# A change to a kernel

A Trainium2 kernel in raw Bass. Each change is traced through the code before it is run; then its result is given, and at the end why.

## The inputs

From the reference program:

~~~python
D_MODEL = 1024
BATCH = 1
SEQ = 256
DEPTH = 2
N_MIXERS = 2
HEAD_DIM = 64
N_HEADS = D_MODEL // HEAD_DIM
ATTN_WIDTH = N_HEADS * HEAD_DIM
ROPE_THETA = 10000.0
NORM_EPS = 1e-6
NSA_KV_HEADS = 2
NSA_GROUP = N_HEADS // NSA_KV_HEADS
NSA_KV_WIDTH = NSA_KV_HEADS * HEAD_DIM
NSA_BRANCHES = 3
CMP_LEN = 32
CMP_STRIDE = 16
CMP_HIDDEN = 256
SLC_LEN = 64
SLC_TOP = 16
WIN_LEN = 512
NSA_IN = ATTN_WIDTH + 6 * NSA_KV_WIDTH + ATTN_WIDTH + NSA_BRANCHES * N_HEADS
SLC_Q_BLOCK = 32
WIN_Q_BLOCK = 128
DIL_PATTERNS = ((128, 1), (512, 4), (2048, 16))
DIL_GROUP_HEADS = (N_HEADS - 2 * (N_HEADS // 3), N_HEADS // 3, N_HEADS // 3)
DIL_IN = 4 * ATTN_WIDTH
DIL_Q_BLOCK = 32
CHUNK = 64
Q_BLOCK = 128
NEG_INF = -1e30
LN_EPS = 1e-5
RMS_EPS = 1e-6
MLA_HEADS = 8
MLA_Q_RANK = 384
MLA_KV_RANK = 256
MLA_NOPE = 64
MLA_ROPE = 32
MLA_V = 64
SWA_HEADS = 8
SWA_KV_HEADS = 2
SWA_WINDOW = 128
SWA_LEFT_CHUNKS = SWA_WINDOW // CHUNK
FOX_HEADS = 8
CK_HEADS = 8
CK_LEFT_CHUNKS = 8
def setup_inputs(seed=0):
    out = dict(first_inputs(seed))
    for name, value in second_inputs(seed + 1).items():
        if name != "x":
            out[name + "_2"] = value
    return out
def setup_inputs(seed=0):
    import zlib
    import numpy as np
    out = dict(_drawn_inputs(seed))
    spreads = {}
    factors = {'norm_g': 4.83,
     'ada_b': 4.11,
     'nsa_pe_k': 8.0,
     'nsa_pe_v': 8.0,
     'nsa_ck_w1': 3.87,
     'nsa_ck_w2': 3.81,
     'ab_q_norm_2': 8.0,
     'ab_kv_norm_2': 8.0,
     'ab_sinks_2': 8.0,
     'cd_rel_bias_2': 7.991}
    for name, (base, spread) in spreads.items():
        noise = np.random.default_rng([zlib.crc32(name.encode()), seed]).standard_normal(out[name].shape)
        drawn = base * np.exp(spread * noise) if base else spread * noise
        out[name] = jnp.asarray(drawn.astype(out[name].dtype))
    for name, factor in factors.items():
        out[name] = (out[name] * factor).astype(out[name].dtype)
    return out
~~~

## The kernel

This version passes the check below. Parts that the changes do not touch are left out, as marked.

~~~python
from contextlib import ExitStack
import numpy as np
import concourse.bass as bass
from concourse import mybir
P = 128
D = 1024
T = 256
NT = T // P
KT = D // P
H = 16
DH = 64
HALF = DH // 2
# ... lines 13 to 19 left out
NSA_C, NSA_W = 8, 358
DIL_C, DIL_W, DIL_K = 8, 512, KT // 2
AB_C, AB_W = 4, 360
CD_C, CD_W = 10, 308
OUT_C, OUT_W, OUT_K = 4, 512, KT // 2
# ... lines 25 to 28 left out
NCMP = 15
# ... lines 30 to 32 left out
SCALE = DH ** -0.5
MLA_SCALE = 96 ** -0.5
SW = 3 * P
FOXW = DH + 2
VW = DH + 1
VP = DH + 2
# ... lines 39 to 43 left out
TAB = {}
# ... lines 45 to 54 left out
        self.eng, self.own, self.n, self.turns = eng, own, {}, None
    def mark(self, ins, sem):
        ins.then_inc(sem, 1)
        self.n[sem.name] = self.n.get(sem.name, 0) + 1
    def done(self, ins, sem=None):
        sem = self.own if sem is None else sem
        self.mark(ins, sem)
        self.eng.wait_ge(sem, self.n[sem.name] + (0 if self.turns is None else self.turns * self.per[sem.name]))
    def enter(self, turns, per):
        self.turns, self.per = turns, {k.name: v for k, v in per.items()}
# ... lines 65 to 67 left out
        self.turns = None
# ... lines 69 to 74 left out
def over(ap, axis, n):
    a = ap.unsqueeze(axis)
    shape = list(a.shape)
    shape[axis] = n
    return a.broadcast_to(shape)
def two_stacks(nc, a, out):
    with ExitStack() as ctx:
        def sem(name):
            return ctx.enter_context(nc.semaphore(name))
        def stage(name, names):
            return Signals(ctx, nc, name, names)
        at_byte = [-(-nc.sbuf_base // 32) * 32]
        place = {}
        def sb(name, shape, dt=F32, over=None, skip=0):
            size = -(-4 * int(np.prod(shape[1:])) // 32) * 32
            if over is None:
                place[name] = at_byte[0]
                at_byte[0] += size
                assert at_byte[0] <= nc.sbuf_top, (name, at_byte[0], nc.sbuf_top)
            else:
                place[name] = place[over] + skip
            return nc.alloc_sbuf_tensor_at(name, list(shape), dt, offset=place[name])
        x = sb("x", [P, NT, D])
        tok = sb("tok", [P, NT, D])
        rotk = sb("rotk", [P, NT, D])
        hTh = sb("hTh", [P, KT, T], F32R)
        u = sb("u", [P, NT, 4 * D])
        qT = sb("qT", [P, 8, T])
        kT = sb("kT", [P, 8, T])
        q2T = sb("q2T", [P, 8, T])
# ... lines 105 to 107 left out
        scr = sb("scr", [P, 4, SW + 2])
        probT = sb("probT", [P, 4, SW])
# ... lines 110 to 112 left out
        act = sb("act", [P, 2, T], over="u", skip=4 * 2 * T)
        acth = sb("acth", [P, 2, T], F32R, over="u", skip=8 * 2 * T)
        actl = sb("actl", [P, 2, T], F32R, over="u", skip=12 * 2 * T)
# ... lines 116 to 121 stand in the diff
        tab = sb("tab", [P, TAB_W])
        mod0 = sb("mod0", [P, 3 * D])
        cTh = sb("cTh", [P, 5, T], F32R, over="mod0")
        cTl = sb("cTl", [P, 5, T], F32R, over="mod0", skip=4 * 5 * T)
        bias8 = sb("bias8", [P, 8 * SW])
        vec = sb("vec", [P, 2, D])
        small = sb("small", [P, 384 + 256 + 8 + 8 + KT])
        cb = sb("cb", [P, KT, 32])
        tmp = sb("tmp", [P, 2, 512])
        negmax = sb("negmax", [P, H, 2])
        den = sb("den", [P, H, 2])
        rden = sb("rden", [P, 2 * H, 2])
        gate = sb("gate", [P, NT, 48])
# ... lines 135 to 152 left out
        negsink = sb("negsink", [P, 8])
        G = [ctx.enter_context(nc.psum_tensor(f"G{i}", [P, 512], F32)) for i in range(4)]
        S = [ctx.enter_context(nc.psum_tensor(f"S{i}", [P, 512], F32)) for i in range(2)]
        TB = [ctx.enter_context(nc.psum_tensor(f"T{i}", [P, 512], F32)) for i in range(2)]
        SB = [S, G[0:2]]
        def out_bank(name, p):
            return 3 if p == len(att_jobs[name]) // 2 - 2 else 2
        def att_out(name, j):
            return G[out_bank(name, j // 2)][:, (j % 2) * 256:(j % 2) * 256 + NT * VW].rearrange("p (t d) -> p t d", t=NT)
# ... lines 162 to 167 stand in the diff
        ident = table("ident")
        cos = table("cos").rearrange("p (t d) -> p t d", t=NT)
# ... lines 170 to 175 left out
        sinks, forget = small[:, 640:648], small[:, 648:656]
# ... lines 177 to 190 left out
        hi_done, lo_done = sem("hi_done"), sem("lo_done")
        used = sem("used")
# ... lines 193 to 206 left out
        woven = stage("woven", "turned taken")
        out_ready, shared_ready, item_done = sem("out_ready"), sem("shared_ready"), sem("item_done")
# ... lines 209 to 219 stand in the diff
            return item - (2 if name in APART and item > 1 else 0)
        def item_parts(name, item):
            return item_part(name, item) + (2 if item == 3 else 1)
        first, n_items = {}, 0
        split0, part0 = {}, {}
# ... lines 225 to 247 left out
        def out_high(item):
            half = OUT_K * OUT_W // 2
            if item == 1:
                return [whi[0][:, 2 * half:3 * half], wlo[0][:, 2 * half:3 * half]]
            part = (whi[0], None, whi[1], out_hi3)[item]
            return [part[:, 0:half], part[:, half:2 * half]]
        def out_low(item):
            half = OUT_K * OUT_W // 2
            part = (wlo[0], out_lo1, wlo[1], out_lo3)[item]
            return [part[:, 0:half], part[:, half:2 * half]]
        def out_tile(parts, k):
            return parts[k // 2][:, (k % 2) * OUT_W:(k % 2 + 1) * OUT_W]
        OUT_BANK = ((0, 1), (3, 2))
# ... lines 261 to 270 left out
        def wait_landed(eng, n, more=0):
# ... lines 272 to 281 left out
        def split_done(name, item):
            return NSA_OUT_LOW + 2 * APART.index(name) + item + 1 + (1 if name == "cd_out" else 0)
# ... lines 284 to 327 left out
            dve.tensor_tensor(late_dst[c], late_dst[c], bank[:], ALU.add).then_inc(late["summed"], 1)
# ... lines 329 to 332 left out
        turns = {}
# ... lines 334 to 359 left out
        def turn_bank(name, g):
            if name in SHARED:
# ... lines 362 to 368 stand in the diff
        def turn_pe(pe, name, ready=None, tile=None, only=None):
            groups, _, t0, l0, split = turns[name]
# ... lines 371 to 381 left out
        def turn_act(act_, name, tile=None, only=None):
            groups, g0 = turns[name][0:2]
            for g, (srcs, takes) in of_tile(groups, tile) if only is None else ((only, groups[only]),):
                if name in SHARED and g % 2 == 1:
                    continue
                act_.wait_ge(turn["turned"], g0 + g + 1)
                for take in takes:
                    act_.copy(take[2], turn_src(name, g, take)).then_inc(turn["taken"], 1)
# ... lines 390 to 404 left out
            dve.tensor_copy(dst, G[3 - k % 2][rows[0]:rows[1], cols[0]:cols[1]].rearrange("p (n c) -> p n c", n=n)).then_inc(woven["taken"], 1)
        def turn_low(dve, name, tile=None, only=None):
            groups, _, t0, _, _ = turns[name]
            for g, (srcs, takes) in of_tile(groups, tile) if only is None else ((only, groups[only]),):
                dve.wait_ge(turn["taken"], t0 + g + 1)
                rows, cols, dst, n = takes[0]
                low = dst_low[name][g]
                dve.tensor_tensor(low, turn_src(name, g, takes[0]), dst.bitcast(F32), ALU.subtract).then_inc(turn["low"], 1)
        def rotate(tl, dst, src, c, s, n, half, t, scratch, ready=None):
# ... lines 414 to 424 left out
        def rows_to(dst, src, per=4, width=P, t_n=NT):
# ... lines 426 to 435 left out
        turn_full = rows_to(hTh, blocks_of(tok))
        turn_resid = rows_to(hTh, blocks_of(x))
# ... lines 438 to 444 stand in the diff
        def att_pe(pe, name, behind=None, after=None, bank_free=None, mid=None):
            jobs, b0 = att_jobs[name], att_base[name]
            pairs = len(jobs) // 2
            def turn_probs(j):
                pe.wait_ge(att["probs"], 2 * (b0 + j) + 2)
                if j >= 2:
                    pe.wait_ge(att["turned"], b0 + j - 1)
                for b in range(3):
                    ins = pe.transpose(TB[j % 2][:, b * P:(b + 1) * P], scr[:, j % 4, 1 + b * P:1 + (b + 1) * P], ident)
                ins.then_inc(att["turns"], 1)
            def times_v(j):
                v = jobs[j][2]
                pe.wait_ge(att["turned"], b0 + j + 1)
                o, pt = att_out(name, j), probT[:, j % 4, :]
                pe.matmul(o[:, 0, :], pt[:, 0:P], v[0], start=True, stop=True)
                pe.matmul(o[:, 1, :], pt[:, P:2 * P], v[0], start=True, stop=False)
                pe.matmul(o[:, 1, :], pt[:, 2 * P:SW], v[1], start=False, stop=True).then_inc(att["pv"], 1)
            for p in range(pairs + 2):
# ... lines 463 to 483 left out
                if p >= 2 and p != pairs:
                    if p >= 3:
                        pe.wait_ge(att["outs"], b0 // 2 + min(p, pairs) - 2)
                    for j in (2 * p - 4, 2 * p - 3):
# ... lines 488 to 495 stand in the diff
                for i in (2 * p, 2 * p + 1):
                    if i < n:
                        dve.wait_ge(att["scores"], b0 + i + 1)
                        if i >= 4:
                            dve.wait_ge(att["turns"], b0 + i - 3)
                        s, bank, bias, h = scr[:, i % 4, :], SB[p % 2][i % 2], bias_of(i), i % H
# ... lines 502 to 532 stand in the diff
                    act_.wait_ge(att["turns"], b0 + j + 1)
                    if j >= 4:
                        act_.wait_ge(att["pv"], b0 + j - 3)
                    act_.copy(probT[:, j % 4, :], TB[j % 2][:, 0:SW]).then_inc(att["turned"], 1)
            for p in range(n // 2 + 1):
                if p == n // 2 - 1:
                    copies(p)
                for i in (2 * p, 2 * p + 1):
                    if i < n:
# ... lines 542 to 544 left out
                        act_.activation(s[:, 1 + P:1 + SW], s[:, 1 + P:1 + SW], ACT.Exp, bias=negmax[:, h, 1:2],
                                        scale=-1.0).then_inc(att["probs"], 1)
                    if between is not None and i < n:
                        between(i)
# ... lines 549 to 558 stand in the diff
            return tile[(h % 2) * DH:(h % 2) * DH + DH, h // 2, :]
        def v_of(lo):
# ... lines 561 to 577 stand in the diff
        nsa_plain = rows_to(q2T, blocks_of(u[:, :, NSA_Q:NSA_Q + D]))
# ... lines 579 to 588 left out
        ab_c = rows_to(cTh, blocks_of(tok[:, :, 0:640]))
# ... lines 590 to 595 left out
        ab_rot = heads_first(rows_to(qT, blocks_of(qcat, 96), width=96)) + heads_first(rows_to(kT, blocks_of(kcat, 96), width=96))
        qaug = tok[:, :, 0:8 * FOXW]
        kaug = rotk[:, :, 0:8 * FOXW]
        cd_rot = heads_first(rows_to(qT, blocks_of(qaug, FOXW), width=FOXW)) + heads_first(rows_to(kT, blocks_of(kaug, FOXW), width=FOXW))
        woven_groups = {"dil": [dil_q[1], dil_q[3], dil_k[1], dil_k[3]],
                        "ab": rows_to(q2T, blocks_of(u[:, :, 672:1184])) + rows_to(q2T[:, 4:6, :], blocks_of(kswa)),
                        "cd": rows_to(q2T, blocks_of(u[:, :, 1544:2056])) + rows_to(q2T[:, 4:8, :], blocks_of(u[:, :, 2056:2568]))}
        woven0 = {"dil": 0, "ab": 4, "cd": 8}
# ... lines 604 to 611 stand in the diff
            plan_turn(name, groups, name in dst_low)
# ... lines 613 to 703 left out
        def _(pool):
# ... lines 705 to 718 left out
            def pitch_v(lo, n, src, ready):
                vx = v_pitched(lo, n)
                for t in range(NT):
                    pool.tensor_copy(vx[:, t, :, 0:DH], u[:, t, src:src + n * DH].rearrange("p (n d) -> p n d", n=n)).then_inc(ready, 1)
                pool.memset(vx[:, :, :, DH], 1.0).then_inc(ready, 1)
# ... lines 724 to 813 left out
            pool.wait_ge(bias8_free, 1)
# ... lines 815 to 826 stand in the diff
            load_vec(6)
# ... lines 828 to 831 left out
            for n, (lo, base) in enumerate(((0, P), (P, 0), (2 * P, P))):
                pool.wait_ge(ffn[0]["act_ready"], 7 + 3 * n)
                pool.dma_start(b8[:, :, lo:lo + P], bass.AP(tensor=rel_rows.tensor, offset=base + P - 1, ap=[[row - 1, P], [P * row, heads_n], [1, P]])).then_inc(ck_loaded, 16)
            half_w = KT * CD_W // 2
            pool.wait_ge(hi_done, part0["cd_in"] + 2)
# ... lines 837 to 850 stand in the diff
            load_vec(10)
# ... lines 852 to 857 left out
            pool.tensor_tensor(x[:, 0, 0:512], x[:, 0, 0:512], b_last[:, 0:512], ALU.add).then_inc(norm["half"], 1)
# ... lines 859 to 861 left out
        def _(pe):
# ... lines 863 to 992 left out
            def turn_half(i, first_, ready, value):
                pe.wait_ge(ready, value)
                for g in (first_, first_ + 1):
                    turn_pe(pe, f"o{i}", only=g)
            def project_out(i, name, half_ready, all_ready, next_turn, next_ready, early=True):
# ... lines 998 to 1047 left out
                item(3, 0, 3).then_inc(outp["full"], 1)
                item(1, 1, 4).then_inc(outp["full"], 1)
                pe.matmul(S[0][:, 0:P], ident, ident, start=True, stop=True).then_inc(used, 1)
# ... lines 1051 to 1056 stand in the diff
                return ready
            def first_products(c, t, half, k0=0, k1=KT // 2):
                pe.wait_ge(turn["low"], turns["h0"][3] + 2 * half + t + 1)
                pe.wait_ge(lo_done, part0["nsa_in"] + 2 * half + c + 1)
# ... lines 1061 to 1289 left out
            gemm("ab_in", proj["ab_in"], AB_C, AB_W, 0, "x0", norm_tiles(2), 8, between=latents_turn)
# ... lines 1291 to 1293 left out
            def latents_rotated(g):
                if g == 0:
                    pe.wait_ge(ab_s["rot_ready"], 1)
                    pe.wait_ge(ab_s["nope"], 2)
                if g == 4:
                    pe.wait_ge(ab_s["nope"], 4)
# ... lines 1300 to 1321 stand in the diff
            residual(0, 1, 12)
            first_gate_up("f0", ffn[0], 1)
# ... lines 1324 to 1326 left out
            turn_pe(pe, "x1", norm_tiles(6), 0)
# ... lines 1328 to 1335 left out
            gemm("cd_in", proj["cd_in"], CD_C, CD_W, 0, "x1", norm_tiles(6), behind=decay_behind)
            pe.wait_ge(cd_s["aug_ready"], 1)
            def banks_taken(g):
                if g == 4:
# ... lines 1340 to 1348 stand in the diff
            residual(1, 1, 16)
            first_gate_up("f1", ffn[1], 1)
            ffn_pe("ffn1", ffn[1])
        @block.scalar
        def _(sc_e):
            tl = Tally(sc_e, act_step)
# ... lines 1355 to 1456 left out
            def project_out(i, name, att_last):
                sc_e.wait_ge(att["scores"], att_base[att_last] + len(att_jobs[att_last]))
                high_out(name, 2)
                turn_act(sc_e, f"o{i}", only=2)
                turn_act(sc_e, f"o{i}", only=3)
                high_out(name, 3)
                if i == 0:
                    high("dil_in", 0, 0, DIL_K * DIL_W)
                elif i == 1:
# ... lines 1466 to 1471 stand in the diff
                        n = 2 * t + half
                        if n < 3:
                            sc_e.wait_ge(st["full"], n + 1)
# ... lines 1475 to 1691 left out
            for t in range(NT):
                sc_e.copy(qcat[:, t, :].rearrange("p (h d) -> p h d", h=8)[:, :, 0:DH],
                         u[:, t, 1536:2304].rearrange("p (h d) -> p h d", h=8)[:, :, 0:DH]).then_inc(ab_s["nope"], 1)
            def keys_nope(t):
                sc_e.wait_ge(proj["ukv"]["taken"], 2 * t + 2)
                sc_e.copy(kcat[:, t, :].rearrange("p (h d) -> p h d", h=8)[:, :, 0:DH],
# ... lines 1698 to 1711 stand in the diff
                sc_e.activation(fox[:, 1, :], fox[:, 1, :], ACT.Exp, scale=-1.0).then_inc(cd_s["f_exp"], 1)
                sc_e.wait_ge(cd_s["f_exp"], 1)
# ... lines 1714 to 1721 stand in the diff
            row_spread(1)
        @block.vector
        def _(dve):
            tl = Tally(dve, dve_step)
# ... lines 1726 to 1780 left out
            def layer_norm(i, g, b, pieces, t):
                moments([], t, pieces, True, EPS_LN)
# ... lines 1783 to 1792 stand in the diff
                    for j in range(2):
# ... lines 1794 to 1798 left out
            def low_out(name, item):
                n = first[name] + item
                part = part0[name] + item_part(name, item) + 1
                raw, hi, lo = ring[:, n % 2, 0:OUT_K * OUT_W], out_high(item), out_low(item)
                if item == 3:
                    for half in range(2):
                        at = half * OUT_K * OUT_W // 2
                        dve.wait_ge(hi_done, part + half)
                        TT(lo[half], raw[:, at:at + OUT_K * OUT_W // 2], hi[half].bitcast(F32), ALU.subtract).then_inc(lo_done, 1)
# ... lines 1808 to 1820 stand in the diff
                    dve.wait_ge(outp["full"], 4 * i + n + 1)
                    cols = slice(half * OUT_W, (half + 1) * OUT_W)
                    y, part = G[OUT_BANK[half][t]][:], x[:, t, cols]
                    if gatev is None:
                        done(STT(part, part, ALPHA, y, ALU.mult, ALU.add), outp["taken"])
                    else:
                        done(TT(tmp[:, n % 2, :], y, gatev[:, cols], ALU.mult), outp["taken"])
                        done(TT(part, part, tmp[:, n % 2, :], ALU.add), norm["resid"])
                    if gatev is None:
                        done(dve.bn_stats(bstat[:, t, half, :], part))
# ... lines 1831 to 1884 left out
            def ffn_out(i, n, g, b):
# ... lines 1886 to 1912 left out
                else:
# ... lines 1914 to 1920 left out
                    variance_of_last()
# ... lines 1922 to 1938 stand in the diff
            gain0 = next_vec()
# ... lines 1940 to 2005 left out
                done(dve.tensor_copy(vx[:, t, :, 0:DH].rearrange("p (b g) d -> p b g d", b=2), src), nsa_s["v_ready"])
# ... lines 2007 to 2237 left out
            for t in range(NT):
                rotate(tl, qcat[:, t, :].rearrange("p (h d) -> p h d", h=8)[:, :, DH:96],
                       u[:, t, 1536:2304].rearrange("p (h d) -> p h d", h=8)[:, :, DH:96], cos_m, sin_m, 8, 16, t, flat,
                       ab_s["rot_ready"] if t == 1 else None)
# ... lines 2242 to 2249 stand in the diff
                def between(half):
# ... lines 2251 to 2257 stand in the diff
            g6, b6 = next_vec(), next_vec()
# ... lines 2259 to 2285 left out
            dve.wait_ge(cd_s["cum"], 1)
            for t in range(NT):
                c = S[0][:, t * 8:(t + 1) * 8].unsqueeze(2)
                done(TS(qa[t][:, :, DH:DH + 1], c, 1.0 / SCALE, None, ALU.mult))
# ... lines 2290 to 2298 stand in the diff
            g8, b8 = next_vec(), next_vec()
            ffn_out(1, 8, g8, b8)
def shape_tables():
    f = np.float32
    tab = np.zeros((P, TAB_W), f)
    def put(name, v):
        lo, hi = TAB[name]
# ... lines 2306 to 2310 left out
    for half, c, s, inv in ((HALF, "cos", "sin", f(10000.0) ** (-np.arange(HALF, dtype=f) / f(HALF))),
                            (16, "cos_m", "sin_m", f(10000.0) ** (-np.arange(0, 32, 2, dtype=f) / f(32)))):
# ... lines 2313 to 2378 left out
~~~

## The check

Each version is built for the chip and then run in the instruction-level simulator with its race detector on. The run must end, and the outputs must be finite and agree with the reference within bounds. A version can fail by a data race, a semaphore race, a deadlock, NaN or inf, wrong values, a read of memory that it has not written, or a refusal by the build. The simulator fills memory that was never written with NaN and refuses most reads of bytes that still belong to an earlier tile.

## Change 1, to the kernel above

~~~diff
--- before.py
+++ after.py
@@ -116,6 +116,8 @@
         hT2 = sb("hT2", [P, KT, 2, T], F32R, over="u", skip=16 * 2 * T)
         gsum = sb("gsum", [P, 2, T], over="u", skip=16 * 2 * T + 8 * KT * T)
         oTl = sb("oTl", [P, OUT_K, T], F32R, over="q2T", skip=4 * OUT_K * T)
+        kTl = sb("kTl", [P, OUT_K, T], F32R, over="kT")
+        oT = sb("oT", [P, KT, T], over="tok")
         out_lo1 = sb("out_lo1", [P, OUT_K * OUT_W], F32R, over="rotk")
         out_hi3 = sb("out_hi3", [P, OUT_K * OUT_W], F32R, over="u")
         out_lo3 = sb("out_lo3", [P, OUT_K * OUT_W], F32R, over="u", skip=24576)
@@ -162,6 +164,10 @@
         def att_outs(name, p):
             both = G[out_bank(name, p)][:].rearrange("p (j w) -> p j w", j=2)[:, :, 0:NT * VW]
             return both.rearrange("p j (t d) -> p j t d", t=NT)
+        def column_bank(q):
+            return G[3 - q % 2]
+        def column_low(k):
+            return kTl[:, k, :] if k < OUT_K else oTl[:, k - OUT_K, :]
         def table(name):
             lo, hi = TAB[name]
             return tab[:, lo:hi]
@@ -209,11 +215,12 @@
         proj = {n: stage(n, "full taken") for n in ("nsa_in", "dil_in", "ab_in", "uq", "ukv", "cd_in")}
         outp = stage("outp", "full taken")
         ffn = [stage(f"ffn{i}", "gu_hi gu_lo dn_hi dn_lo gu_full gate_sum up_sum silu_done hidden high act_ready tiles alpha_set") for i in range(2)]
-        att = stage("att", "scores maxes probs turns turned pv outs")
+        att = stage("att", "scores maxes probs turns turned pv outs recips")
+        cols = stage("cols", "low last_cast last_low")
         nsa_s = stage("nsa", "pos_turned pos_taken cmp_copied cmp_sub cmp_summed kc_ready blocks hidden hidden_act hid_turned hid_taken hid8 kv_full kcT_ready vbd scored cmp_exp cmp_prob cmp_turned cmp_taken cmp_out cmp_added added rot_ready keys_ready gates_exp v_ready")
         dil_s = stage("dil", "rot_ready lse_in lse_out v_ready share gated")
-        ab_s = stage("ab", "c_ready nope rot_ready v_ready squared sink_in sink_exp")
-        cd_s = stage("cd", "f_in f_exp f_ln f_ready cum aug_ready v_ready")
+        ab_s = stage("ab", "c_ready nope rot_ready squared")
+        cd_s = stage("cd", "f_in f_exp f_ln f_ready cum aug_ready")
         APART = ("dil_out", "ab_out", "cd_out")
         OUTS = ("nsa_out",) + APART
         def item_part(name, item):
@@ -362,7 +369,7 @@
                 return banks_of(name)[g % len(banks_of(name))]
             if name in ("f0", "f1"):
                 return (TB[0], TB[1], S[1], TB[1])[g]
-            return (S + TB)[g] if name in ("o0", "o1", "o2", "o3", "ab_c") else TB[g % 2]
+            return (S + TB)[g] if name in ("o0", "o1", "ab_c") else TB[g % 2]
         def turn_src(name, g, take):
             rows, cols, dst, n = take
             return turn_bank(name, g)[rows[0]:rows[1], cols[0]:cols[1]].rearrange("p (n c) -> p n c", n=n)[:, :, P - dst.shape[2]:]
@@ -438,7 +445,7 @@
         turn_ffn = rows_to(hT2[:, :, 0, :], blocks_of(x))
         low_full = [takes[0][2] for _, takes in rows_to(hTl, blocks_of(tok))]
         dst_low = {name: low_full for name in ("h1", "x0", "x1")}
-        for name in ("o0", "o1", "o2", "o3"):
+        for name in ("o0", "o1"):
             dst_low[name] = [oTl[:, :, 0:P], oTl[:, :, P:T], low_full[1], low_full[3]]
         dst_low["h0"] = [low_full[g] for g in (0, 2, 1, 3)]
         dst_low["f0"] = dst_low["f1"] = [takes[0][2] for _, takes in rows_to(hT2[:, :, 1, :], blocks_of(x))]
@@ -488,8 +495,139 @@
                         times_v(j)
                 if after is not None:
                     after(p)
-        def att_dve(dve, tl, name, bias_of, scale_of, take, sink=None, between=None, behind=None):
-            done, TT = tl.done, dve.tensor_tensor
+        def columns_pe(pe, name, behind, tail):
+            jobs, b0 = att_jobs[name], att_base[name]
+            pairs = len(jobs) // 2
+            def scores(p):
+                if p >= 2:
+                    pe.wait_ge(att["maxes"], 2 * (b0 + 2 * (p - 1)))
+                two = [(jobs[2 * p + e][0], jobs[2 * p + e][1], SB[p % 2][e]) for e in range(2)]
+                for q, k, bank in two:
+                    pe.matmul(bank[:, 0:P], q[:, 0:P], k[:, 0:P], start=True, stop=True)
+                for q, k, bank in two:
+                    pe.matmul(bank[:, P:SW], q[:, P:T], k[:, 0:T], start=True, stop=True).then_inc(att["scores"], 1)
+            def turn_probs(j):
+                pe.wait_ge(att["probs"], 2 * (b0 + j) + 2)
+                if j >= 2:
+                    pe.wait_ge(att["turned"], b0 + j - 1)
+                for b in range(3):
+                    ins = pe.transpose(TB[j % 2][:, b * P:(b + 1) * P], scr[:, j % 4, 1 + b * P:1 + (b + 1) * P], ident)
+                ins.then_inc(att["turns"], 1)
+            def spread_sums(q):
+                pe.wait_ge(att["recips"], att_pairs[name] + q + 1)
+                if q >= 2:
+                    pe.wait_ge(att["outs"], b0 // 2 + q - 1)
+                for t in range(NT):
+                    for e in range(2):
+                        pe.transpose(column_bank(q)[e * DH:(e + 1) * DH, T + t * P:T + (t + 1) * P],
+                                     rden[:, 2 * q + e, t:t + 1].broadcast_to([P, DH]), ident)
+            def times_v(q):
+                pe.wait_ge(att["turned"], b0 + 2 * q + 2)
+                for half in range(2):
+                    for e in range(2):
+                        j = 2 * q + e
+                        o, pt, v = column_bank(q)[e * DH:(e + 1) * DH, :], probT[:, j % 4, :], jobs[j][2]
+                        if half == 0:
+                            pe.matmul(o[:, 0:T], v[0], pt[:, 0:T], start=True, stop=False)
+                        else:
+                            pe.matmul(o[:, P:T], v[1], pt[:, 2 * P:SW], start=False, stop=True).then_inc(att["pv"], 1)
+            for p in range(pairs):
+                scores(p)
+                if p >= 1:
+                    for j in (2 * p - 2, 2 * p - 1):
+                        turn_probs(j)
+                behind(p)
+                if p >= 2:
+                    spread_sums(p - 2)
+                    times_v(p - 2)
+            spread_sums(pairs - 2)
+            times_v(pairs - 2)
+            for j in (2 * pairs - 2, 2 * pairs - 1):
+                turn_probs(j)
+            tail()
+            spread_sums(pairs - 1)
+            times_v(pairs - 1)
+        def columns_dve(dve, tl, name, bias_of, scale_of, sink=lambda i: None, behind=None):
+            done = tl.done
+            jobs, b0 = att_jobs[name], att_base[name]
+            n = len(jobs)
+            pairs = n // 2
+            def maxima(i):
+                dve.wait_ge(att["scores"], b0 + i + 1)
+                if i >= 4:
+                    dve.wait_ge(att["turns"], b0 + i - 3)
+                s, bank, bias, h = scr[:, i % 4, :], SB[i // 2 % 2][i % 2], bias_of(i), i % H
+                least, scale = 3e38, scale_of(i)
+                if sink(i) is not None:
+                    least = sink(i)
+                    for at in (0, SW + 1):
+                        dve.tensor_copy(s[:, at:at + 1], least)
+                tl.mark(dve.tensor_tensor_reduce(s[:, 1:1 + P], bank[:, 0:P], bias[:, 0:P], -scale, least, ALU.add, ALU.min,
+                                                 negmax[:, h, 0:1]), att["maxes"])
+                tl.mark(dve.tensor_tensor_reduce(s[:, 1 + P:1 + SW], bank[:, P:SW], bias[:, P:SW], -scale, least, ALU.add, ALU.min,
+                                                 negmax[:, h, 1:2]), att["maxes"])
+            def recips(q):
+                dve.wait_ge(att["probs"], 2 * (b0 + 2 * q + 2))
+                done(dve.reciprocal(rden[:, 2 * q:2 * q + 2, :], den[:, 2 * q:2 * q + 2, :]), att["recips"])
+            def evict(q):
+                dve.wait_ge(att["pv"], b0 + 2 * q + 2)
+                bank = column_bank(q)
+                done(dve.tensor_tensor(oT[:, q, :], bank[:, 0:T], bank[:, T:2 * T], ALU.mult), att["outs"])
+            def last_low(q):
+                dve.wait_ge(cols["last_cast"], last0[name] + q - pairs + 3)
+                if q == pairs - 2:
+                    dve.wait_ge(att["scores"], b0 + n)
+                dve.tensor_tensor(column_low(q), oT[:, q, :], hTh[:, q, :].bitcast(F32), ALU.subtract).then_inc(cols["last_low"], 1)
+            for p in range(pairs):
+                for i in (2 * p, 2 * p + 1):
+                    maxima(i)
+                if p >= 1:
+                    recips(p - 1)
+                if p >= 2:
+                    evict(p - 2)
+                behind(p)
+            evict(pairs - 2)
+            recips(pairs - 1)
+            last_low(pairs - 2)
+            return lambda: evict(pairs - 1), lambda: last_low(pairs - 1)
+        def columns_act(act_, name, sink=lambda i: False):
+            n, b0 = len(att_jobs[name]), att_base[name]
+            pairs = n // 2
+            def copy_turned(j):
+                act_.wait_ge(att["turns"], b0 + j + 1)
+                if j >= 4:
+                    act_.wait_ge(att["pv"], b0 + j - 3)
+                act_.copy(probT[:, j % 4, :], TB[j % 2][:, 0:SW]).then_inc(att["turned"], 1)
+            def exps(i):
+                act_.wait_ge(att["maxes"], 2 * (b0 + i) + 2)
+                h, s, more = i % H, scr[:, i % 4, :], 1 if sink(i) else 0
+                for t, at in enumerate((slice(1 - more, 1 + P), slice(1 + P, 1 + SW + more))):
+                    act_.activation(s[:, at], s[:, at], ACT.Exp, bias=negmax[:, h, t:t + 1], scale=-1.0,
+                                    accum_out=den[:, h, t:t + 1]).then_inc(att["probs"], 1)
+            def last_cast(q):
+                act_.wait_ge(att["outs"], b0 // 2 + q + 1)
+                act_.copy(hTh[:, q, :], oT[:, q, :]).then_inc(cols["last_cast"], 1)
+            for p in range(pairs):
+                for e in range(2):
+                    if p >= 1:
+                        copy_turned(2 * p - 2 + e)
+                    exps(2 * p + e)
+            last_cast(pairs - 2)
+            for e in range(2):
+                copy_turned(2 * pairs - 2 + e)
+            return lambda: last_cast(pairs - 1)
+        def columns_pool(pool, tl, name):
+            b0, n = att_base[name], len(att_jobs[name])
+            for c in range(n // 4 - 1):
+                pool.wait_ge(att["outs"], b0 // 2 + 2 * c + 2)
+                tl.done(pool.tensor_copy(hTh[:, 2 * c:2 * c + 2, :], oT[:, 2 * c:2 * c + 2, :]))
+                if 2 * c >= OUT_K:
+                    pool.wait_ge(att["scores"], b0 + n)
+                part = (kTl[:, 2 * c:2 * c + 2, :] if 2 * c < OUT_K else oTl[:, 2 * c - OUT_K:2 * c - OUT_K + 2, :])
+                pool.tensor_tensor(part, oT[:, 2 * c:2 * c + 2, :], hTh[:, 2 * c:2 * c + 2, :].bitcast(F32),
+                                   ALU.subtract).then_inc(cols["low"], 1)
+        def att_dve(dve, tl, name, bias_of, scale_of, take, between=None, behind=None):
+            done = tl.done
             jobs, b0 = att_jobs[name], att_base[name]
             n = len(jobs)
             for p in range(n // 2 + 2):
@@ -502,31 +640,19 @@
                         if i >= H:
                             dve.wait_ge(att["probs"], 2 * (b0 + i - H) + 2)
                         least, scale = 3e38, scale_of(i)
-                        if sink is not None and sink(i) is not None:
-                            least = sink(i)
                         tl.mark(dve.tensor_tensor_reduce(s[:, 1:1 + P], bank[:, 0:P], bias[:, 0:P], -scale, least, ALU.add, ALU.min,
                                                          negmax[:, h, 0:1]), att["maxes"])
                         tl.mark(dve.tensor_tensor_reduce(s[:, 1 + P:1 + SW], bank[:, P:SW], bias[:, P:SW], -scale, least, ALU.add, ALU.min,
                                                          negmax[:, h, 1:2]), att["maxes"])
                     if between is not None:
                         between(i)
-                if sink is not None and 2 * p < n and sink(2 * p) is not None:
-                    rows = slice(2 * p, 2 * p + 2)
-                    dve.wait_ge(att["maxes"], 2 * (b0 + 2 * p + 2))
-                    done(TT(den[:, rows, :], negmax[:, rows, :], over(sinks[:, 2 * p - 8:2 * p - 6], 2, NT), ALU.add), ab_s["sink_in"])
                 if p >= 2:
                     dve.wait_ge(att["pv"], b0 + 2 * p - 2)
                     o, jobs_of = att_outs(name, p - 2), slice(2 * p - 4, 2 * p - 2)
-                    rows = slice((2 * p - 4) % H, (2 * p - 4) % H + 2)
-                    summed = o[:, :, :, DH:DH + 1]
-                    if sink is not None and sink(2 * p - 4) is not None:
-                        dve.wait_ge(ab_s["sink_exp"], p - 5)
-                        summed = den[:, rows, :].unsqueeze(3)
-                        done(TT(summed, summed, o[:, :, :, DH:DH + 1], ALU.add))
-                    take(p - 2, o[:, :, :, 0:DH], summed, rden[:, jobs_of, :])
+                    take(p - 2, o[:, :, :, 0:DH], o[:, :, :, DH:DH + 1], rden[:, jobs_of, :])
                 if behind is not None:
                     behind(p)
-        def att_act(act_, name, sink=lambda i: False, between=None, behind=None):
+        def att_act(act_, name, between=None, behind=None):
             n, b0 = len(att_jobs[name]), att_base[name]
             def copies(p):
                 for j in (2 * p - 2, 2 * p - 1):
@@ -549,10 +675,6 @@
                 if p >= 1:
                     if p != n // 2 - 1:
                         copies(p)
-                    if sink(2 * p - 2):
-                        rows = slice(2 * p - 2, 2 * p)
-                        act_.wait_ge(ab_s["sink_in"], p - 4)
-                        act_.activation(den[:, rows, :], den[:, rows, :], ACT.Exp).then_inc(ab_s["sink_exp"], 1)
                 if behind is not None:
                     behind(p)
         def pair(tile, h):
@@ -561,17 +683,21 @@
             return [u[:, t, lo:lo + VW] for t in range(NT)]
         def v_pitched(lo, n):
             return u[:, :, lo:lo + n * VP].rearrange("p t (n w) -> p t n w", n=n)
-        NSA_V, DIL_V, MLA_V, SWA_V, FOX_V, CK_V = 0, 0, 2560 + DH, 3592, 3080, 0
+        NSA_V, DIL_V, MLA_V, SWA_V, FOX_V, CK_V = 0, 0, 2560 + DH, 1312, 1024, 2568
+        def v_plain(lo):
+            return [u[:, t, lo:lo + DH] for t in range(NT)]
         def twin(tile, h, g):
             return tile[(h % 2) * DH:(h % 2) * DH + DH, g, :]
         nsa_jobs = [(pair(qT, h), twin(kT, h, br * 2 + h // 8), v_of(NSA_V + VP * (2 * br + h // 8))) for br in range(2) for h in range(H)]
         dil_jobs = [(pair(qT, h), pair(kT, h), v_of(DIL_V + VP * h)) for h in range(H)]
-        mla_jobs = [(qT[0:96, h, :], kT[0:96, h, :], v_of(MLA_V + P * h)) for h in range(8)]
-        swa_jobs = [(pair(q2T, h), twin(q2T, h, 4 + h // 4), v_of(SWA_V + VP * (h // 4))) for h in range(8)]
-        fox_jobs = [(qT[0:FOXW, h, :], kT[0:FOXW, h, :], v_of(FOX_V + VP * h)) for h in range(8)]
-        ck_jobs = [(pair(q2T, h), twin(q2T, h, 4 + h // 2), v_of(CK_V + VP * h)) for h in range(8)]
+        mla_jobs = [(qT[0:96, h, :], kT[0:96, h, :], v_plain(MLA_V + P * h)) for h in range(8)]
+        swa_jobs = [(pair(q2T, h), twin(q2T, h, 4 + h // 4), v_plain(SWA_V + DH * (h // 4))) for h in range(8)]
+        fox_jobs = [(qT[0:FOXW, h, :], kT[0:FOXW, h, :], v_plain(FOX_V + DH * h)) for h in range(8)]
+        ck_jobs = [(pair(q2T, h), twin(q2T, h, 4 + h // 2), v_plain(CK_V + DH * h)) for h in range(8)]
         att_jobs = {"nsa": nsa_jobs, "dil": dil_jobs, "ab": mla_jobs + swa_jobs, "cd": fox_jobs + ck_jobs}
         att_base, heads_n = {}, 0
+        att_pairs = {"ab": 0, "cd": len(mla_jobs + swa_jobs) // 2}
+        low0, last0 = {"ab": 0, "cd": 3}, {"ab": 0, "cd": 2}
         for name, jobs in att_jobs.items():
             att_base[name] = heads_n
             heads_n += len(jobs)
@@ -604,8 +730,7 @@
         turn_halves = [turn_full[g] for g in (0, 2, 1, 3)]
         for name, groups in (("h0", turn_halves), ("nsa_kc", nsa_kc), ("nsa_plain", nsa_plain), ("nsa_rot", nsa_rot), ("o0", turn_halves),
                              ("h1", turn_full), ("dil_rot", dil_rot), ("o1", turn_halves), ("x0", turn_resid), ("ab_c", ab_c),
-                             ("ab_rot", ab_rot), ("o2", turn_halves), ("f0", turn_ffn), ("x1", turn_resid), ("cd_rot", cd_rot),
-                             ("o3", turn_halves), ("f1", turn_ffn)):
+                             ("ab_rot", ab_rot), ("f0", turn_ffn), ("x1", turn_resid), ("cd_rot", cd_rot), ("f1", turn_ffn)):
             if name in SHARED:
                 drawn0[name] = drawn_n
                 drawn_n += len(groups) // 2
@@ -815,12 +940,9 @@
             pool.dma_start(bias8[:], a["swa_bias"]).then_inc(swa_loaded, 16)
             rstd_of(3)
             rstd_of(4)
-            pool.wait_ge(proj["ab_in"]["taken"], 2 * AB_C)
-            pitch_v(SWA_V, 2, 1312, ab_s["v_ready"])
-            pool.wait_ge(ab_s["nope"], 4)
-            pool.memset(u[:, :, 2560 + P:2560 + 9 * P].rearrange("p t (h w) -> p t h w", h=8)[:, :, :, 0], 1.0).then_inc(ab_s["v_ready"], 1)
             wait_turned(pool, "ab_rot")
             split_item("ab_out")
+            columns_pool(pool, tl, "ab")
             rstd_of(5)
             pool.wait_ge(ffn[0]["act_ready"], 4)
             load_vec(5)
@@ -837,14 +959,11 @@
             pool.tensor_tensor(wlo[1][:, 0:half_w], ring[:, (first["cd_in"] + 1) % SLOTS, 0:half_w], whi[1][:, 0:half_w].bitcast(F32),
                                ALU.subtract).then_inc(item_done, 1)
             rstd_of(6)
-            pool.wait_ge(proj["cd_in"]["taken"], 2 * CD_C)
-            pitch_v(FOX_V, 8, 1024, cd_s["v_ready"])
-            pool.wait_ge(cd_s["aug_ready"], 1)
-            pitch_v(CK_V, 8, 2568, cd_s["v_ready"])
             load_vec(7)
             load_vec(8)
             wait_turned(pool, "cd_rot")
             split_item("cd_out")
+            columns_pool(pool, tl, "cd")
             rstd_of(7)
             pool.wait_ge(ffn[1]["act_ready"], 4)
             load_vec(9)
@@ -1051,6 +1170,44 @@
                 item(2, 1, 4).then_inc(used, 1)
                 turn_pe(pe, next_turn, next_ready, 0)
                 item(3, 1, 4).then_inc(outp["full"], 1)
+            def column_item(name, n, t):
+                half, late_half = n // 2, n % 2
+                bank = G[OUT_BANK[half][t]]
+                ts = slice(t * P, (t + 1) * P)
+                hi, lo = out_high(n), out_low(n)
+                rows = [(late_half * OUT_K + k, k) for k in range(OUT_K)]
+                last = last0[name[0:2]]
+                if n < 2:
+                    pe.wait_ge(item_done, split_done(name, n))
+                pe.wait_ge(cols["low"], low0[name[0:2]] + OUT_K // 2 + late_half)
+                for kk, k in rows:
+                    if n >= 2 and (k == 0 or n == 3 and k == OUT_K // 2):
+                        pe.wait_ge(hi_done, part0[name] + item_part(name, n) + 1 + k // 2)
+                    if kk >= KT - 2:
+                        pe.wait_ge(cols["last_cast"], last + kk - KT + 3)
+                    pe.matmul(bank[:], hTh[:, kk, ts], out_tile(hi, k), start=(late_half == 0 and k == 0), stop=False)
+                for kk, k in rows:
+                    if n == 2 and k == 0:
+                        pe.wait_ge(lo_done, part0[name] + item_parts(name, n))
+                    elif n == 3 and k % 2 == 0:
+                        pe.wait_ge(lo_done, part0[name] + item_parts(name, n) - (1 if k == 0 else 0))
+                    pe.matmul(bank[:], hTh[:, kk, ts], out_tile(lo, k), start=False, stop=False)
+                for kk, k in rows:
+                    if kk >= KT - 2:
+                        pe.wait_ge(cols["last_low"], last + kk - KT + 3)
+                    ins = pe.matmul(bank[:], column_low(kk)[:, ts], out_tile(hi, k), start=False, stop=(late_half == 1 and k == OUT_K - 1))
+                return ins
+            def project_columns(name, next_turn, next_ready):
+                column_item(name, 0, 1).then_inc(used, 1)
+                pe.wait_ge(att["outs"], att_base[name[0:2]] // 2 + len(att_jobs[name[0:2]]) // 2)
+                column_item(name, 2, 0)
+                column_item(name, 1, 0).then_inc(outp["full"], 1)
+                column_item(name, 3, 0).then_inc(outp["full"], 1)
+                column_item(name, 1, 1).then_inc(outp["full"], 1)
+                pe.matmul(S[0][:, 0:P], ident, ident, start=True, stop=True).then_inc(used, 1)
+                column_item(name, 2, 1).then_inc(used, 1)
+                turn_pe(pe, next_turn, next_ready, 0)
+                column_item(name, 3, 1).then_inc(outp["full"], 1)
             def norm_tiles(i):
                 def ready(g):
                     pe.wait_ge(*((norm["ready"], norm_ready(i) - 1 + g // 2) if g % 2 else (norm["half"], norm_half(i) + 1 + g // 2)))
@@ -1300,22 +1457,20 @@
                     pe.wait_ge(proj["ukv"]["taken"], 4)
             turn_pe(pe, "ab_rot", latents_rotated)
             wait_turned(pe, "ab_rot", 6)
-            pairs0 = att_base["ab"] // 2
-            def second_half(name, i, base, values):
+            def second_half(name):
                 def behind(p):
                     if p == 0:
                         wait_turned(pe, f"{name}_rot")
-                        pe.wait_ge(*values)
                     if p < 2:
                         weave_turn(pe, name, 2 * p)
                         weave_turn(pe, name, 2 * p + 1)
                     if p == 2:
                         pe.wait_ge(woven["taken"], woven0[name] + 4)
-                    if p == 8:
-                        turn_half(i, 0, att["outs"], base + 4)
                 return behind
-            att_pe(pe, "ab", second_half("ab", 2, pairs0, (ab_s["v_ready"], NT + 2)))
-            project_out(2, "ab_out", None, (att["outs"], pairs0 + 8), "f0", norm_tiles(5))
+            def first_item(name):
+                return lambda: column_item(name, 0, 0).then_inc(used, 1)
+            columns_pe(pe, "ab", second_half("ab"), first_item("ab_out"))
+            project_columns("ab_out", "f0", norm_tiles(5))
             residual(0, 0, 11)
             first_gate_up("f0", ffn[0], 0)
             turn_pe(pe, "f0", norm_tiles(5), 1)
@@ -1340,9 +1495,8 @@
                     pe.wait_ge(proj["cd_in"]["taken"], 2 * CD_C)
             turn_pe(pe, "cd_rot", banks_taken)
             wait_turned(pe, "cd_rot", 6)
-            pairs0 = att_base["cd"] // 2
-            att_pe(pe, "cd", second_half("cd", 3, pairs0, (cd_s["v_ready"], 2 * (NT + 1))))
-            project_out(3, "cd_out", None, (att["outs"], pairs0 + 8), "f1", norm_tiles(7))
+            columns_pe(pe, "cd", second_half("cd"), first_item("cd_out"))
+            project_columns("cd_out", "f1", norm_tiles(7))
             residual(1, 0, 15)
             first_gate_up("f1", ffn[1], 0)
             turn_pe(pe, "f1", norm_tiles(7), 1)
@@ -1466,6 +1620,11 @@
                     high("ab_in", 0, 0, KT * AB_W, (0,))
                 if i < 2:
                     row_squares(i, 0)
+            def project_columns(name, last_cast):
+                sc_e.wait_ge(att["scores"], att_base[name[0:2]] + len(att_jobs[name[0:2]]))
+                high_out(name, 2)
+                last_cast()
+                high_out(name, 3)
             def take_wide(name, st, at, w, behind=None):
                 for t in range(NT):
                     for half in range(2):
@@ -1698,14 +1857,7 @@
                          u[:, t, 2560:3584].rearrange("p (h d) -> p h d", h=8)[:, :, 0:DH]).then_inc(ab_s["nope"], 1)
             take_wide("ukv", proj["ukv"], 2560, 512, keys_nope)
             turn_act(sc_e, "ab_rot")
-            def weave_out(i, name):
-                def behind(p):
-                    if p == 8:
-                        turn_act(sc_e, f"o{i}", only=0)
-                        turn_act(sc_e, f"o{i}", only=1)
-                return behind
-            att_act(sc_e, "ab", sink=lambda i: i >= 8, behind=weave_out(2, "ab_out"))
-            project_out(2, "ab_out", "ab")
+            project_columns("ab_out", columns_act(sc_e, "ab", sink=lambda i: i >= 8))
             ffn_act("ffn0", "f0", ffn[0])
             def forget_gate():
                 sc_e.wait_ge(cd_s["f_in"], 1)
@@ -1714,8 +1866,7 @@
                 sc_e.activation(fox[:, 1, :], fox[:, 1, :], ACT.Ln, bias=1.0).then_inc(cd_s["f_ln"], 1)
             project_in("cd_in", "x1", CD_C, CD_W, behind=forget_gate)
             turn_act(sc_e, "cd_rot")
-            att_act(sc_e, "cd", behind=weave_out(3, "cd_out"))
-            project_out(3, "cd_out", "cd")
+            project_columns("cd_out", columns_act(sc_e, "cd"))
             ffn_act("ffn1", "f1", ffn[1])
             row_mean(1, 0)
             row_mean(1, 1)
@@ -1783,10 +1934,6 @@
                 done(STT(x[:, t, :], x[:, t, :], mv[:, t, 0:1], g, ALU.subtract, ALU.mult))
                 dve.wait_ge(norm["rstd"], 2 * i + t + 1)
                 scale_halves(i, b, t)
-            def set_pair(p, o, summed, r):
-                done(dve.reciprocal(r.unsqueeze(3), summed))
-                dst = tok[:, :, 2 * p * DH:(2 * p + 2) * DH].rearrange("p t (j d) -> p j t d", j=2)
-                done(TT(dst, o, over(r, 3, DH), ALU.mult), att["outs"])
             def set_gated(p, o, summed, r, sig=None):
                 done(dve.reciprocal(r.unsqueeze(3), summed))
                 for t in (1, 0):
@@ -1808,13 +1955,19 @@
                 else:
                     dve.wait_ge(hi_done, part)
                     TT(wlo[1][:, 0:OUT_K * OUT_W], raw, whi[1][:, 0:OUT_K * OUT_W].bitcast(F32), ALU.subtract).then_inc(lo_done, 1)
-            def project_out(i, name, gatev, between, finish, turn_name, ahead=None):
-                turn_low(dve, f"o{i}", only=2)
-                low_out(name, 2)
-                turn_low(dve, f"o{i}", only=3)
+            def project_out(i, name, gatev, between, finish, turn_name, ahead=None, last=None):
                 if gatev is None:
+                    evict_last, low_last = last
+                    low_out(name, 2)
+                    evict_last()
+                    low_last()
+                    dve.wait_ge(cols["low"], low0[name[0:2]] + 1)
                     done(TS(alpha_ident, ident, ALPHA, None, ALU.mult), ffn[i - 2]["alpha_set"])
-                elif i == 0:
+                else:
+                    turn_low(dve, f"o{i}", only=2)
+                    low_out(name, 2)
+                    turn_low(dve, f"o{i}", only=3)
+                if i == 0:
                     scale_gain(mod1)
                 low_out(name, 3)
                 def evict(n, t, half):
@@ -1922,17 +2075,14 @@
                     center(1, 1)
                 dve.wait_ge(norm["rstd"], 2 * n + 2)
                 scale_halves(n, b, 1)
-            def weave_out(name, i, out_name):
+            def draws(name):
                 def behind(p):
                     if p < 2:
                         weave_draw(dve, name, 2 * p)
                         weave_draw(dve, name, 2 * p + 1)
-                    if p == 8:
-                        turn_low(dve, f"o{i}", only=0)
-                        turn_low(dve, f"o{i}", only=1)
                 return behind
-            def attention(name, bias_of, take, scale=lambda i: SCALE, sink=None, between=None, behind=None):
-                att_dve(dve, tl, name, bias_of, scale, take, sink, between, behind)
+            def attention(name, bias_of, take, scale=lambda i: SCALE, between=None, behind=None):
+                att_dve(dve, tl, name, bias_of, scale, take, between, behind)
             dve.wait_ge(x_loaded, 16)
             for t in range(NT):
                 moments([x[:, t, c * 512:(c + 1) * 512] for c in range(2)], t, 2, False, EPS_RMS)
@@ -2242,8 +2392,8 @@
             turn_draw(dve, "ab_rot")
             wait_turned(dve, "ab_rot")
             dve.wait_ge(swa_loaded, 16)
-            attention("ab", lambda i: table("chunk") if i < 8 else bias8[:, (i - 8) * SW:(i - 7) * SW], set_pair,
-                      scale=lambda i: MLA_SCALE if i < 8 else SCALE, sink=lambda i: negsink[:, i - 8:i - 7] if i >= 8 else None, behind=weave_out("ab", 2, "ab_out"))
+            last = columns_dve(dve, tl, "ab", lambda i: table("chunk") if i < 8 else bias8[:, (i - 8) * SW:(i - 7) * SW],
+                               lambda i: MLA_SCALE if i < 8 else SCALE, lambda i: negsink[:, i - 8:i - 7] if i >= 8 else None, draws("ab"))
             note(bias8_free)
             g5, b5 = next_vec(), next_vec()
             def before_ffn(i):
@@ -2251,7 +2401,7 @@
                     if half == 0:
                         low_ffn(ffn[i], 0, 0, gu, "gu")
                 return between
-            project_out(2, "ab_out", None, before_ffn(0), lambda t: layer_norm(5, g5, b5, 2, t), "f0")
+            project_out(2, "ab_out", None, before_ffn(0), lambda t: layer_norm(5, g5, b5, 2, t), "f0", last=last)
             note(vec_used)
             note(vec_used)
             ffn_dve(0, "ffn0", "f0")
@@ -2290,9 +2440,10 @@
                 done(TS(ka[t][:, :, DH + 1:DH + 2], c, -1.0 / SCALE, None, ALU.mult), cd_s["aug_ready"] if t == 1 else None)
             turn_draw(dve, "cd_rot")
             wait_turned(dve, "cd_rot")
-            attention("cd", lambda i: table("causal") if i < 8 else bias8[:, (i - 8) * SW:(i - 7) * SW], set_pair, behind=weave_out("cd", 3, "cd_out"))
+            last = columns_dve(dve, tl, "cd", lambda i: table("causal") if i < 8 else bias8[:, (i - 8) * SW:(i - 7) * SW], lambda i: SCALE,
+                               behind=draws("cd"))
             g7, b7 = next_vec(), next_vec()
-            project_out(3, "cd_out", None, before_ffn(1), lambda t: layer_norm(7, g7, b7, 2, t), "f1")
+            project_out(3, "cd_out", None, before_ffn(1), lambda t: layer_norm(7, g7, b7, 2, t), "f1", last=last)
             note(vec_used)
             note(vec_used)
             ffn_dve(1, "ffn1", "f1")
~~~

### Trace

1. The hunks in order.
 - Buffers: `kTl` over kT, `oT` over tok.
 - Helpers: `column_bank(q)` = G[3 - q % 2]; `column_low(k)`.
 - Semaphores: `recips` added to att, new stage `cols`; sink and v_ready semaphores dropped.
 - `turn_bank`/`dst_low`/turn plan lose o2 and o3.
 - New `columns_pe`, `columns_dve`, `columns_act`, `columns_pool`, touching S, TB, G[0..3], scr, den, rden, probT, oT, hTh, kTl, oTl.
 - `att_dve`/`att_act` lose the sink.
 - V offsets become plain columns of u (SWA 1312, FOX 1024, CK 2568).
 - Pool drops `pitch_v` for ab and cd and runs `columns_pool`.
 - PE gains `column_item`, `project_columns`; ACT gains its own `project_columns`; DVE `project_out` takes `last`; callers follow.

2. Space. `kTl` is 4*256*4 = 4096 bytes inside the 8192 of kT. `oT` is 8*256*4 = 8192 bytes, exactly tok. Nothing grows.

3. V data. `fox_jobs` reads `u[:, t, 1024+64h : +64]`, and the removed `pitch_v(FOX_V, 8, 1024, ...)` copied from that same place. CK reads 2568 and SWA reads 1312, again the removed sources. MLA reads 2624+128h, the second half of each 128-column block of ukv. The waits on `ukv taken 4` and on `cd_in taken 2*CD_C` are in PE's rotated turns. Does an output weight tile cover V too early? `out_hi3` covers u bytes 0..8191 and `out_lo3` 24576..32767. `high_out(name, 3)` follows `last_cast(7)`, which waits `outs >= b0//2 + 8`. DVE's `low_out(name, 3)` follows `evict_last()`. Both come after the last `pv`, so this closes.

4. Scores. At p=2 PE waits `maxes >= 2*(b0+2)`, which is both maxima of jobs 0 and 1 in S. At p=7 it waits `2*(b0+12)`, jobs 10 and 11 in G[0:2]. Both match SB[p%2]. DVE waits `turns >= b0+i-3` at i=4, so slot 0 has been transposed.

5. Sinks. For i=8, `tensor_copy` writes columns 0 and 385 of slot 0, then the reduce takes `least = negsink`. ACT reads 0:129 and 129:386, one pad each, giving exp(sink - max) inside `accum_out`. PE transposes columns 1..384 only. ACT waits `maxes` from a later instruction on the strict-FIFO Vector queue. The denominator is right.

6. PSUM product. probT columns 0:128 are keys 0 for queries 0, 128:256 keys 0 for queries 1, 256:384 keys 1 for queries 1. `pe.matmul(o[:, 0:T], v[0], pt[:, 0:T], start=True...)` followed by `o[:, P:T]` with v[1], start=False, forms [64, 256]. Does start on e=1 clear the bits of e=0? Outputs sit on partitions 0..63 and 64..127; the Trainium skill's PSUM page puts a clear on the bank times the quadrants written, so the two are independent. The clear also leaves the data of columns 256:512, which the earlier transposes wrote, intact. That closes.

7. The transposes. `rden[:, 2*q+e, t:t+1].broadcast_to([P, DH])` gives [64, 128] of reciprocals over queries, in columns 256+128t. `recips(0)` waits `probs >= 2*(b0+2)`. `spread_sums(q)` at q=2 waits `outs >= b0//2+1`, eviction of pair 0, before rewriting G[3]. At q=7 it waits +6, pair 5 out of G[2]. Weaves use G[3] and G[2], and `behind(2)` waits `woven taken +4` before `spread_sums(0)`. Closed.

8. The eviction: `done(dve.tensor_tensor(oT[:, q, :], bank[:, 0:T], bank[:, T:2 * T], ALU.mult), att["outs"])` with `bank = column_bank(q)`, a `nc.psum_tensor`. Both tensor inputs, [128, 256] each, are in PSUM. Is one of them a pointer scalar, exempt from the rule? No, both are full tensors of a two-source instruction. The Trainium skill's PSUM page says a VectorE instruction may take at most one tensor input from PSUM; with two, the chip reads the second as zeros and reports nothing. The same operation elsewhere, `TT(tmp[:, n % 2, :], y, gatev[:, cols], ALU.mult)`, pairs a PSUM y with an SBUF gate, and the removed `set_pair` took its reciprocal from SBUF rden. So the new instruction is illegal for its operands. It occurs eight times in each of ab and cd. If nothing refuses it, oT is v times zero and both attention outputs vanish.

9. Pool. c=0 waits outs +2, then writes kTl 0:2 over kT heads 0,1, whose scores are done. c=1 waits +4 and writes 2:4. c=2 writes oTl 0:2 over q2T 4:6 after `scores >= b0+16`. hTh is copied with `tl.done` before the subtraction reads it. `low` counts 3 per attention, agreeing with `low0 = {"ab": 0, "cd": 3}`. Pool touches no PSUM.

10. Tail. ACT's `last_cast(6)` waits outs +7, which DVE's `evict(pairs - 2)` gives before `last_low(6)` waits `last_cast >= last0+1`. PE's `turn_probs(14)` needs exps already issued ahead of that cast. The `column_item(name, 0, 0)` call writes G[0] after probs 14 and 15, so the maxima of pair 7 have left G[0:2]. It waits low +2, heads 0..7. `column_item(2, 0)` writes G[3] only after outs +8. DVE's `low_out(name, 2)` waits for ACT's high part, which follows ACT's last turned copies. No cycle shows. `cols = slice(...)` is local to the inner `evict`, so `cols["low"]` still finds the stage.

11. Weighing. Order, aliases and counts close in the printed lines. The fault is step 8: two PSUM tensor inputs on VectorE, certain on every schedule. It is visible statically, so an operand check in the build meets it first. Without such a check the symptom would be wrong finite values. Whether the builder has that check is not in the printed lines; an operand rule broken by a static instruction makes refusal the likelier forecast.

Verdict before the run: the build refuses it (chance of passing: 17 in 100).

### Result

The version was refused by the build.

~~~text
AssertionError: tensor_tensor: in0 and in1 cannot both be in PSUM; an instruction reads at most one non-scalar input from PSUM (copy one to SBUF first)
  line 1874, in two_stacks: @block.vector
  line 2395, in _: last = columns_dve(dve, tl, "ab", lambda i: table("chunk") if i < 8 else bias8[:, (i - 8) * SW:(i - 7) * SW],
  line 587, in columns_dve: evict(p - 2)
  line 575, in evict: done(dve.tensor_tensor(oT[:, q, :], bank[:, 0:T], bank[:, T:2 * T], ALU.mult), att["outs"])
~~~

## Trying a fix

Step 8 found it. The message's in0 and in1 are `bank[:, 0:T]` and `bank[:, T:2 * T]` in `evict`, reached through `evict(p - 2)`. A repair must bring the spread reciprocals into SBUF before the product; `oT[:, q, :]` has the right shape and is free there.

~~~diff
--- before.py
+++ after.py
@@ -573,5 +573,6 @@
                 dve.wait_ge(att["pv"], b0 + 2 * q + 2)
                 bank = column_bank(q)
-                done(dve.tensor_tensor(oT[:, q, :], bank[:, 0:T], bank[:, T:2 * T], ALU.mult), att["outs"])
+                done(dve.tensor_copy(oT[:, q, :], bank[:, T:2 * T]))
+                done(dve.tensor_tensor(oT[:, q, :], bank[:, 0:T], oT[:, q, :], ALU.mult), att["outs"])
             def last_low(q):
                 dve.wait_ge(cols["last_cast"], last0[name] + q - pairs + 3)
~~~

The copy has one PSUM input, and the product then has one in PSUM and one in SBUF. `done` on the Vector engine's own semaphore orders the copy before the product, which rewrites the same elements in place. `outs` still counts once per pair, so no reader sees the copied reciprocals, and no space is added. The remaining risk is a second fault behind the build refusal, in left-out lines or in the unmarked sink copies. Chance of passing: 71 in 100.

The patched version was refused by the build.

~~~text
DOES NOT COMPILE: (Matmult: I-3060)Source Kernel "kernel:"File "kernel.py",line 522 [INTERNAL_ERROR] [NCC_IBIR151] PSUM partition on transpose matrix multiplication outputs must be 0, got partition 64 instead!
[cut]
~~~

### A second try, on top of the first

The first fault is gone: the `tensor_tensor` assertion no longer appears, and a second fault that it hid now shows. The text is cut, but its error is whole. Partition 64 is the start of a transpose's output, where 0 is required. `spread_sums`, added by the change, writes `column_bank(q)[e * DH:(e + 1) * DH, ...]`; DH is 64, so e = 0 starts at 0 and e = 1 at 64, in both column attentions. The other transpose that the change adds, in `turn_probs`, writes all partitions from 0. A repair must put head e's reciprocals on partitions 64e to 64e + 63 by an instruction allowed there. An ordinary matmul is: the `times_v` products go to the same rows. With `ident` as its moving operand it gives the same values.

~~~diff
--- before.py
+++ after.py
@@ -520,6 +520,6 @@
                 for t in range(NT):
                     for e in range(2):
-                        pe.transpose(column_bank(q)[e * DH:(e + 1) * DH, T + t * P:T + (t + 1) * P],
-                                     rden[:, 2 * q + e, t:t + 1].broadcast_to([P, DH]), ident)
+                        pe.matmul(column_bank(q)[e * DH:(e + 1) * DH, T + t * P:T + (t + 1) * P],
+                                  rden[:, 2 * q + e, t:t + 1].broadcast_to([P, DH]), ident, start=True, stop=True)
             def times_v(q):
                 pe.wait_ge(att["turned"], b0 + 2 * q + 2)
~~~

Each matmul sums a reciprocal against one 1 and 127 zeros, so column n holds query n's reciprocal on 64 partitions. Its start clears only written-bits, so the columns for t = 0 keep their data when t = 1 follows, and `times_v` starts its own columns afterwards. Order and counts stay. The risks are a refusal of the step-0 stationary operand, a later fault that the build stopped short of, or one in left-out lines. Chance of passing: 74 in 100.

The patched version passed the check.

The run confirms that both refusals are gone and that the patched version passes the check; it was not run on a chip. The patch cures both faults. The version with the first edit alone never ran: the build stopped at the second refusal. The change keeps its column layout and gives up one thing: each eviction becomes two Vector instructions, with a wait between them. The copy also stays behind the `pv` wait.

## Why change 1 failed

The Trainium skill's PSUM page gives VectorE at most one tensor input from PSUM; `column_bank(q)` is `G[3 - q % 2]`, so both factors lay there. Before the change, `set_pair` multiplied the PSUM product by reciprocals kept in SBUF `rden`, which protected these lines.

The runs showed a second rule, from the build's own message: a float32 transpose's PSUM output must start at partition 0. `spread_sums` broke it at e = 1. An ordinary float32 matmul is not bound by it: the products in `times_v` already start there. With `ident` as moving operand it writes the same reciprocals, and its start clears written-bits without touching data.

On a chip. The build refuses this version, so no program exists and nothing reaches a chip.

The trace in hindsight. The forecast of a refusal was right, and step 8 decided it: it named the very `tensor_tensor` in `evict`, both PSUM inputs and the exemption for scalars, and its eight calls per attention recount correctly (q = 0 to 5 in the loop, then 6 and 7). Step 11 left open whether the builder holds the operand check; the assertion settles that it does. Step 7 closed the transposes on shape and order and did not ask where their outputs may start, so the second refusal was not foreseen. The patched version keeps the waits of steps 4, 7, 9 and 10, and it passed with them.

To carry over. When a change writes or rewrites a VectorE instruction that reads PSUM, check the memory of every tensor input: at most one may lie in PSUM, a pointer scalar not counted. A second tensor input must be brought to SBUF first. Check the start partition of each new float32 transpose's output as well: the build accepts only 0, while a plain float32 matmul, as in `times_v`, may start at 64.
